# A change to a kernel

A Trainium2 kernel in raw Bass. Each change is traced through the code before it is run; then its result is given, and at the end why.

## The inputs

From the reference program:

~~~python
D_MODEL = 1024
BATCH = 1
SEQ = 512
DEPTH = 1
D_MIX = D_MODEL
SB_HEAD_DIM = 64
D_SB = D_MIX // 2
SB_HEADS = D_SB // SB_HEAD_DIM
BLOCK_Q = 128
D_LRU = D_MIX // 4
LRU_BLOCKS = 4
LRU_BLOCK = D_LRU // LRU_BLOCKS
LRU_CONV_WIDTH = 4
LRU_C = 8.0
D_CONF = D_MIX // 4
CONF_CONV_WIDTH = 31
D_IN = 3 * D_SB + 2 * D_LRU + 2 * D_CONF
N_GROUPS = 4
EXPERTS_PER_GROUP = 8
N_EXPERTS = N_GROUPS * EXPERTS_PER_GROUP
TOP_K_FINE = 2
D_EXPERT = D_MODEL // 2
MOE_BLOCK = 256
EPS = 1e-6
CTX_LEN = 256
GRID_W = 64
MIX_W = D_MODEL
F_W = MIX_W // 2
F_GROUPS = 4
F_GROUP_W = F_W // F_GROUPS
DN_W = MIX_W - F_W
DN_HEADS = 4
DK = DN_W // DN_HEADS
DV = DN_W // DN_HEADS
QK_W = DN_HEADS * DK
V_W = DN_HEADS * DV
CONV_CH = 2 * QK_W + V_W
W_IN = F_W + CONV_CH + V_W + 4 * DN_HEADS
CONV_K = 3
CHUNK = 64
N_EXPERTS_2 = N_GROUPS * EXPERTS_PER_GROUP
TOP_K = 2
D_EXPERT_2 = D_MODEL // 2
MOE_BLOCK_2 = 128
_drawn_inputs = setup_inputs
def setup_inputs(seed=0):
    out = dict(first_inputs(seed))
    for name, value in second_inputs(seed + 1).items():
        if name != "x":
            out[name + "_2"] = value
    return out
def setup_inputs(seed=0):
    import zlib
    import numpy as np
    out = dict(_drawn_inputs(seed))
    spreads = {}
    factors = {'lru_ba': 8.0,
     'lru_bx': 6.032,
     'conf_ln_b': 3.786,
     'conf_pw_b': 2.976,
     'ctx_2': 8.0,
     'c_ctx_2': 8.0,
     'b_mod_2': 6.599,
     'norm1_g_2': 8.0,
     'onorm_g_2': 8.0,
     'norm2_g_2': 8.0,
     'b_group_2': 8.0,
     'b_router_2': 8.0,
     'final_g_2': 2.84}
    for name, (base, spread) in spreads.items():
        noise = np.random.default_rng([zlib.crc32(name.encode()), seed]).standard_normal(out[name].shape)
        drawn = base * np.exp(spread * noise) if base else spread * noise
        out[name] = jnp.asarray(drawn.astype(out[name].dtype))
    for name, factor in factors.items():
        out[name] = (out[name] * factor).astype(out[name].dtype)
    return out
~~~

## The kernel

This version passes the check below. Parts that the changes do not touch are left out, as marked.

~~~python
from contextlib import ExitStack
import concourse.bass as bass
from concourse import mybir
ALU = mybir.AluOpType
ACT = mybir.ActivationFunctionType
F32 = mybir.dt.float32
I32 = mybir.dt.int32
U32 = mybir.dt.uint32
AX = mybir.AxisListType.X
P = 128
T = 512
D = 1024
KD = D // P
TT = T // P
HD = 64
NH = 8
CTX = 256
TC = CTX // P
NE = 32
NG = 4
EG = NE // NG
DE = 512
CAP = 64
NOV = 2 * T // CAP - 1
# ... lines 25 to 34 left out
NB = [len(b) for b in BLOCKS]
# ... lines 36 to 38 left out
NBLK = [n + NOV for n in NB]
# ... lines 40 to 42 left out
NOWHERE = 8192.0
# ... lines 44 to 46 left out
LN_EXP = "natural_log_exp_and_others"
RING = 6
NR = NG + NE
PARAMS = [
    ("g1", KD), ("gq", 1), ("gk", 1), ("lcw", 2 * CW), ("lcb", 2), ("lba", 2), ("lbx", 2), ("lam", 2),
# ... lines 52 to 60 stand in the diff
for _name, _width in PARAMS:
# ... lines 62 to 64 left out
class Banks:
    def __init__(self, banks, full, free):
        self.banks, self.full, self.free, self.names = banks, full, free, []
    def deal(self, pe, name):
        n = len(self.names)
        if n >= len(self.banks):
            pe.wait_ge(self.free, n - len(self.banks) + 1)
        self.names.append(name)
        return self.banks[n % len(self.banks)]
    def at(self, name):
        return self.names.index(name) + 1
    def bank(self, name):
        return self.banks[self.names.index(name) % len(self.banks)]
def build(nc, a, out):
    with ExitStack() as ctx:
# ... lines 80 to 82 left out
        def S(name):
            if name not in sems:
                sems[name] = ctx.enter_context(nc.semaphore(name))
            return sems[name]
# ... lines 87 to 89 left out
        arena = sb("arena", [P, 6 * UNIT])
        par = sb("par", [P, NPAR])
        mats = sb("mats", [P, len(MATS), P])
        rw = sb("rw", [P, 2, KD, NR])
# ... lines 94 to 102 left out
        M = {n: mats[:, i, :] for i, n in enumerate(MATS)}
        def pcol(name, j=0, w=1):
            c = PCOL[name][0] + j
            return par[:, c:c + w]
        def area(slot, at, n):
            o = slot * UNIT + at
            return arena[:, o:o + n]
        def chunks(ap, w):
            return ap.rearrange("p (c n) -> p c n", n=w)
        def bc(ap, axis, shape):
            return ap.unsqueeze(axis).to_broadcast(shape)
# ... lines 114 to 119 left out
        eps, one, gq8, lam8, lamt = small(1), small(1), small(1), small(2), small(4)
        ssq, rstd, cs = small(4), small(4), small(2 * KD)
        mAn, mBn, mAp, mBp = small(KD), small(KD), small(KD), small(KD)
        aX, aC = small(KD), small(KD)
        mc = chunks(small(8 * KD), KD)
        MC = ["x0", "x1", "x3", "x4", "x3p", "x4p", "c0", "c1"]
# ... lines 126 to 129 left out
        slots_any = smalli[0:CAP, 0:54]
        homes_any = smalli[:, 54:108]
# ... lines 132 to 136 left out
        V = Banks(psum[0:4], S("full_v"), S("free_v"))
        C = Banks(psum[4:8], S("full_s"), S("free_s"))
# ... lines 139 to 154 left out
        U_K, U_Q, U_V, U_FX, U_Z, U_DFT = range(U_F, U_F + 6)
# ... lines 156 to 161 left out
        def unit(u, rows=KD):
# ... lines 163 to 226 left out
        lr, li, lt_, la = (chunks(area(4, 1024 * i, 1024), T) for i in range(4))
# ... lines 228 to 234 stand in the diff
        sg = [area(5, 512 * i, 512) for i in range(2)]
# ... lines 236 to 239 left out
        def route(n, w=None):
            o = rt[0]
            rt[0] += n
            assert rt[0] <= 4096
            ap = area(5, o, n)
            return chunks(ap, w) if w else ap
        lg = route(TT * NR, NR)
# ... lines 247 to 265 stand in the diff
        hT0 = chunks(area(0, 0, 4096), T)
        wkc, wvc = (chunks(area(i, 0, 4096), 512) for i in (0, 2))
        hTc = chunks(area(3, 0, 2048), CTX)
# ... lines 269 to 293 left out
        y2f, y2o = chunks(area(2, 0, 2048), T), zT
# ... lines 295 to 306 left out
        AB = slot(U_V, 0, 4096).rearrange("p (s g n) -> p s g n", s=TT, g=4)
# ... lines 308 to 312 left out
        TORDER = (1, 2, 0, 3)
# ... lines 314 to 321 left out
        def hd(ap, h):
            return ap[:, P * h:P * h + P]
# ... lines 324 to 338 left out
        def _(pe):
# ... lines 340 to 344 left out
            def colsum(banks, name, mat, tiles, ready, val, n=T):
                b = banks.deal(pe, name)
                pe.wait_ge(S(ready), val)
# ... lines 348 to 350 left out
            def feature(banks, name, w, col, ap, n=T):
                b = banks.deal(pe, name)
                for k in range(KD):
# ... lines 354 to 373 stand in the diff
                    mm = pe.matmul(hd(b, h), lhs(h) if callable(lhs) else hd(lhs, h),
                                   rhs(h) if callable(rhs) else hd(rhs, h), start=True, stop=True)
# ... lines 376 to 378 left out
            def context():
# ... lines 380 to 385 left out
                for k in range(KD):
                    r = 64 * (k % 2)
                    mm = pe.matmul(b[r:r + 16, 0:CTX], gw[:, k, :], hTc[:, k, :], start=(k < 2), stop=(k >= KD - 2),
                                   skip_group_check=True)
# ... lines 390 to 641 left out
            for h in range(NH):
# ... lines 643 to 645 left out
                if h + 2 < NH:
# ... lines 647 to 657 stand in the diff
                        if last:
                            mm.then_inc(V.full, 1)
                    if n == 0:
                        pe.wait_ge(S("outA_ready"), 4)
                        for t in range(TT):
                            part(t, range(4, 8), False)
                            if t == 1:
                                pe.wait_ge(S("o_taken"), NH // 2)
                                colsum(C, "ss_a", M["ones"], [sqA[:, k, :] for k in range(4)], "sq_y", 8)
                        pe.wait_ge(S("outA_ready"), 8)
# ... lines 668 to 684 stand in the diff
# ... lines 685 to 689 left out
                def gate_up(n):
# ... lines 691 to 696 left out
                    for c in range(KD):
                        x = xTs[u][:, CAP * c:CAP * c + CAP]
                        pe.matmul(GU[0:CAP, :], x, wg_[:, c, :], start=(c == 0), stop=(c == KD - 1),
                                  skip_group_check=True)
# ... lines 701 to 748 left out
                with nc.tensor.Fori(0, (NOV + 1) // 2) as i:
                    for q in range(2):
                        with pe.If(n_over > i * 2 + q):
# ... lines 752 to 774 left out
                            for c in range(4):
                                x = hTs[0][:, CAP * c:CAP * c + CAP]
                                pe.matmul(Y[0:CAP, :], x, wd_[:, c, 0:512], start=(c == 0), stop=(c == 3),
                                          skip_group_check=True)
                                mm = pe.matmul(Y[CAP:2 * CAP, :], x, wd_[:, c, 512:1024], start=(c == 0),
                                               stop=(c == 3), skip_group_check=True)
# ... lines 781 to 798 stand in the diff
                                       start=(s == 0), stop=(s == TT - 1))
                mm.then_inc(V.full, 1)
                if m:
# ... lines 802 to 808 left out
                    for i, name in enumerate(("rbase", "rcap")):
                        pe.matmul(b[:, NE * i:NE * i + NE], pcol(name)[0:NE].to_broadcast([NE, P]),
                                  of_rank[0:NE, 0:NE], start=True, stop=True)
# ... lines 812 to 821 stand in the diff
# ... lines 822 to 833 left out
            for k in range(KD):
# ... lines 835 to 840 stand in the diff
# ... lines 841 to 991 left out
# ... lines 992 to 1013 stand in the diff
        def _(sp):
# ... lines 1015 to 1030 left out
            def load_held(j):
                sp.dma_start(held[j], expert_weights[1][j][HELD]).then_inc(S("ctx_w"), 16)
# ... lines 1033 to 1068 left out
            sp.dma_start(x_tok, a["x"].rearrange("(t p) d -> p t d", p=P)).then_inc(S("x_again"), 16)
            def experts(m):
                load_e(m, 4)
# ... lines 1072 to 1088 stand in the diff
                expert = {}
                for off in range(6, len(STREAM[m])):
                    j, p = STREAM[m][off]
                    if m and j == 0:
                        expert[p] = sp.value_load(ordt[0:1, RANK[p]:RANK[p] + 1], min_val=0, max_val=NE - 1)
                    load_e(m, off, expert.get(p))
                beyond_y = S(f"beyond_y{m}")
                sp.wait_ge(S("routed"), m + 1)
                n_over = sp.value_load(ovt[0:1, NOV:NOV + 1], min_val=0, max_val=NOV)
                with nc.sync.Fori(0, (NOV + 1) // 2) as i:
                    for q in range(2):
                        with sp.If(n_over > i * 2 + q):
                            settle(sp, beyond_y, i * 2 + (q + 1))
                            e = sp.value_load(ovt[0:1, bass.ds(i * 2 + q, 1)], min_val=0, max_val=NE - 1)
                            for j, w in enumerate(expert_weights[m]):
                                src = w[bass.ds(e, 1)].rearrange("e p c n -> (e p) c n")
                                u = U_MOE[m] + len(STREAM[m]) + 3 * q + j
                                sp.dma_start(unit(u, src.shape[1]), src).then_inc(S(f"beyond_w{m}{q}"), 16)
                settle(sp, beyond_y, n_over + 2)
# ... lines 1108 to 1156 left out
            sp.dma_start(m5row, modd[0:1, 5 * D:6 * D].partition_broadcast(P)).then_inc(S("rows"), 16)
            sp.dma_start(b5row, a["bmod"][:, 5 * D:6 * D].partition_broadcast(P)).then_inc(S("rows"), 16)
            sp.dma_start(fgrow, a["fg"].partition_broadcast(P)).then_inc(S("rows"), 16)
# ... lines 1160 to 1163 left out
            sp.wait_ge(S("out1"), 16 * 2)
# ... lines 1165 to 1171 stand in the diff
                def gather(n):
# ... lines 1173 to 1185 left out
                        .then_inc(S(f"stored{u}"), 16)
# ... lines 1187 to 1194 stand in the diff
                n_over = pool.value_load(ovt[0:1, NOV:NOV + 1], min_val=0, max_val=NOV)
# ... lines 1196 to 1244 left out
        def _(act):
            def chain(ins):
                chained[0] += 1
                ins.then_inc(S("act_chain"), 1)
                act.wait_ge(S("act_chain"), chained[0])
            chained = [0]
            A = act.activation
            def take(name, banks=C):
                act.wait_ge(banks.full, banks.at(name))
                return banks.bank(name)
# ... lines 1255 to 1421 left out
            for h in range(NH):
# ... lines 1423 to 1426 left out
                for b, w in ((0, 512), (1, 512), (2, 256)):
                    A(wb[h % 2][:, 512 * b:512 * b + w], z[b][:, 0:w], ACT.Exp).then_inc(S("w_raw"), 1)
# ... lines 1429 to 1431 left out
                    squared(h // 2 - 2)
# ... lines 1433 to 1452 stand in the diff
                act.wait_ge(S("fine"), m + 1)
                A(ev, dv, ACT.Exp).then_inc(S("fine_exp"), 1)
                n0 = BASE[m]
                def take_y(n):
                    q = n % 2
                    act.wait_ge(S("y_done"), n0 + n + 1)
                    positive(act, S(f"stored{q}"), 16 * ((n0 + n) // 2))
                    A(ys[q], Y[:, :], ACT.Copy).then_inc(S("y_taken"), 1)
                def step(n, beside):
                    q = n % 2
                    act.wait_ge(S("gu_done"), n0 + n + 1)
                    positive(act, S("h_done"), n0 + n - 1)
                    A(sg[q][CAP:2 * CAP, :], GU[0:CAP, :], ACT.Silu).then_inc(S("silu_done"), 1)
                    next(beside, None)
                    if n:
                        take_y(n - 1)
                    act.wait_ge(S("ht_done"), n0 + n + 1)
                    A(hTs[q], HT[:, 0:4 * CAP], ACT.Copy).then_inc(S("hts_ready"), 1)
                beside = iter(()) if m else context()
                for n in range(NB[m]):
                    step(n, beside)
                    next(beside, None)
                take_y(NB[m] - 1)
                for _ in beside:
                    pass
                baton = S(f"beyond{m}")
                act.wait_ge(S("routed"), m + 1)
                act.wait_ge(S("stored0"), 16 * ((n0 + NB[m]) // 2))
                n_over = act.value_load(ovt[0:1, NOV:NOV + 1], min_val=0, max_val=NOV)
                with nc.scalar.Fori(0, NOV) as i:
                    with act.If(n_over > i):
                        act.wait_ge(baton, i * 8 + 20)
                        A(sg[0][CAP:2 * CAP, :], GU[0:CAP, :], ACT.Silu).then_inc(baton, 1)
                        act.wait_ge(baton, i * 8 + 23)
                        A(hTs[0], HT[:, 0:4 * CAP], ACT.Copy).then_inc(baton, 1)
# ... lines 1488 to 1496 stand in the diff
                if t < TT:
# ... lines 1498 to 1500 left out
                    A(rstd[:, t:t + 1], rstd[:, t:t + 1], ACT.Exp, scale=-0.5).then_inc(S("rms_ready"), 1)
                if t:
                    for half in range(2):
                        b = take(f"turnX{t - 1}{half}")
                        for j in range(4):
                            k = 4 * half + j
                            ins = A(hT0[:, k, P * (t - 1):P * t], hd(b, j), ACT.Identity, scale=aX[:, k:k + 1],
                                    bias=mc[:, MC.index("x0"), k:k + 1])
# ... lines 1509 to 1608 left out
# ... lines 1609 to 1616 stand in the diff
# ... lines 1617 to 1619 left out
                A(rstd[:, t:t + 1], ssq[:, t:t + 1], ACT.Sqrt, bias=eps, scale=1.0 / D).then_inc(S("rms4"), 1)
        @block.vector
        def _(dve):
            chained = [0]
            def chain(ins):
                chained[0] += 1
                ins.then_inc(S("dve_chain"), 1)
                dve.wait_ge(S("dve_chain"), chained[0])
            def take(name, banks=V):
                dve.wait_ge(banks.full, banks.at(name))
                return banks.bank(name)
            def own(name, banks=V):
                dve.wait_ge(banks.free, banks.at(name))
            def thin(name, n, sizes, buf):
                at = 0
                for i, size in enumerate(sizes):
                    b = take(f"{name}T{i}")
                    o = buf[0:n, at:at + size]
                    chain(CP(o, b[64:64 + n, 0:size]))
                    TTo(o, b[0:n, 0:size], o, ALU.add).then_inc(V.free, 1)
                    at += size
# ... lines 1641 to 1821 left out
            def qk_norm(n):
# ... lines 1823 to 1828 stand in the diff
            STT(lt_, lt_, -2.0, ld, ALU.mult, ALU.mult).then_inc(S("lru_q"), 1)
            TTo(li, li, xconv, ALU.mult)
            at = 0
            for n, more in enumerate((0, 5, 4, 5, 7, 7, 7, 7)):
                if n == 4:
                    modulation(0, 5)
                CP(qk[:, n, :], take(f"qk{n}")[:, :]).then_inc(V.free, 1)
# ... lines 1836 to 1888 left out
# ... lines 1889 to 1914 stand in the diff
                chain(TTo(oh, lc, bc(cm, 2, [P, TT, NG]), ALU.is_equal))
# ... lines 1916 to 1922 left out
                for t in range(TT):
# ... lines 1924 to 1932 stand in the diff
                TTo(dv, v8[:, :, 1], v8[:, :, 0], ALU.subtract).then_inc(S("fine"), 1)
# ... lines 1934 to 1938 left out
                io = bc(pcol("io32", 0, NE), 1, [P, TT, NE])
# ... lines 1940 to 1945 stand in the diff
# ... lines 1946 to 1958 left out
                if m:
# ... lines 1960 to 1970 left out
# ... lines 1971 to 1983 stand in the diff
# ... lines 1984 to 1995 left out
                TTo(m1, m1, sm, ALU.mult)
# ... lines 1997 to 2017 stand in the diff
# ... lines 2018 to 2026 left out
                def step(n):
                    q = n % 2
# ... lines 2029 to 2043 stand in the diff
# ... lines 2044 to 2054 left out
                with nc.vector.Fori(0, NOV) as i:
                    with dve.If(n_over > i):
# ... lines 2057 to 2063 left out
                        ins.then_inc(baton, 1)
# ... lines 2065 to 2078 stand in the diff
            CP(mBp, mc[:, MC.index("x3p"), :]).then_inc(S("gains"), 1)
            dve.wait_ge(S("gains"), 2)
# ... lines 2081 to 2083 left out
            for t in range(TT + 1):
                if t < TT:
                    dve.wait_ge(S(f"y_in{t}"), 16 + 32)
                    o = x_tok[:, t, :]
# ... lines 2088 to 2094 stand in the diff
                dve.wait_ge(S("root2"), i_ + 1)
                o = q2[:, n, :] if n < 4 else k2[:, n - 4, :]
                STT(o, co[i_ % 4], P ** -0.5 if n < 4 else 1.0, rootn[i_ % 2], ALU.mult, ALU.mult)\
# ... lines 2098 to 2103 stand in the diff
                    CP(gt[:, xs_], take("gates")[:, 0:16 * TT].rearrange("p (t n) -> p t n", n=16)).then_inc(V.free, 1)
# ... lines 2105 to 2107 left out
                    STT(gtot[:, xs_], gcum[:, xs_], -1.0, gcum[:, xs_], ALU.mult, ALU.min).then_inc(S("gate_neg"), 1)
                    dve.wait_ge(S("gate_ln"), 2)
                    chain(STT(gval[:, xs_], gcum[:, xs_], 0.0, gtot[:, xs_], ALU.max, ALU.add))
                    TTo(gval[:, xs_], gval[:, xs_], bc(nega, 1, [P, TT, 8]), ALU.mult).then_inc(S("gval"), 1)
# ... lines 2112 to 2262 left out
            for n in range(2):
                for i, t in enumerate(TORDER):
# ... lines 2265 to 2274 stand in the diff
                if t < TT:
# ... lines 2276 to 2299 left out
    return np.concatenate([np.broadcast_to(m[n], (P, P)).astype(np.float32) for n in MATS], axis=1)
# ... lines 2301 to 2314 left out
def kernel(**inputs):
# ... lines 2316 to 2324 left out
    def rows(v):
        return np.broadcast_to(v.reshape(1, -1), (P, v.size))
    def taps(w):
        return w.reshape(w.shape[0], -1, P).transpose(2, 1, 0).reshape(P, -1)
    parts = {
# ... lines 2330 to 2340 left out
        "dtb": rows(i["dt_bias_2"][0]), "alog": rows(i["a_log_2"][0]),
# ... lines 2342 to 2353 stand in the diff
    def down_rows(v):
        return np.concatenate([np.asarray(v, f32), np.zeros(P - len(v), f32)])[:, None]
    parts.update(keyr=rows(ahead), keyc=down_rows(ahead), iop=down_rows(by_e),
                 rbase=down_rows([CAP * FIRSTB[1][p] for p in at_rank]),
                 rcap=down_rows([CAP * (2 if p in TWICE_AT else 1) for p in at_rank]))
# ... lines 2359 to 2392 left out
~~~

## The check

Each version is built for the chip and then run in the instruction-level simulator with its race detector on. The run must end, and the outputs must be finite and agree with the reference within bounds. A version can fail by a data race, a semaphore race, a deadlock, NaN or inf, wrong values, a read of memory that it has not written, or a refusal by the build. The simulator fills memory that was never written with NaN and refuses most reads of bytes that still belong to an earlier tile.

## Change 1, to the kernel above

~~~diff
--- before.py
+++ after.py
@@ -52,9 +52,9 @@
     ("dww", 2 * FW), ("dwb", 2), ("lng", 2), ("lnb", 2), ("pwb", 2), ("gout", KD),
     ("g2n", KD), ("g2p", KD), ("h1n", KD), ("h2n", KD), ("h2p", KD), ("onorm", 1),
     ("cvec", 2 * KD), ("cw2", 12 * 9), ("rbias", NR), ("dtb", 8), ("alog", 8),
-    ("io32", NE), ("base0", NE), ("base1", NE), ("io4", NG), ("io15", NOV), ("bmc", 8 * KD), ("tokf", 2 * TT),
+    ("io32", NE), ("base0", NE), ("base1", NE), ("io4", NG), ("io15", NOV), ("bmc", 8 * KD), ("tokg", 2 * TT), ("toks", 2 * TT),
     ("io64", CAP), ("slot0", max(NBLK) + 1), ("keyr", NE), ("keyc", 1), ("iop", 1), ("rbase", 1), ("rcap", 1),
-    ("e16", 16), ("halfc", 1), ("gone", max(NBLK)),
+    ("e16", 16), ("halfc", 1),
 ]
 PCOL = {}
 NPAR = 0
@@ -228,7 +228,7 @@
         ld = chunks(area(5, 1024, 1024), T)
         x_tok = chunks(area(1, 0, 4096), D)
         xn_tok = chunks(area(2, 0, 4096), D)
-        hT3 = chunks(area(3, 0, 4096), T)
+        hT3 = chunks(area(4, 0, 4096), T)
         xg = [area(4, 1024 * i, 1024)[0:CAP] for i in range(2)]
         xTs = [area(4, 2048 + 512 * i, 512) for i in range(2)]
         hb = [area(4, 3072 + 512 * i, 512)[0:CAP] for i in range(2)]
@@ -247,19 +247,21 @@
         t16, oh, ex = route(16, NG), route(16, NG), route(16, NG)
         cm, mn, gi, wg = route(4), route(4), route(4), route(4)
         fs, v8, eidf, eid = route(32, EG), route(32, 8), route(8, 2), route(8, 2)
-        m1, m2, pick, rk, sm = (route(TT * NE, NE) for _ in range(5))
+        m1, m2, rk, sm = (route(TT * NE, NE) for _ in range(4))
+        pick_all = route(TT * NE)
+        pick = chunks(pick_all, NE)
         cnt, nov, ove, b1 = route(NE), route(NE), route(NE), route(NE)
         by_rank, of_rank, bc_row, key = (area(4, 2560 + 64 * i, 64) for i in range(4))
         dv, ev, den, s12 = route(4), route(4), route(4), route(8)
         ovf = route(16)
         fm = area(4, 0, NE * TT).rearrange("p (t g e) -> p t g e", t=TT, g=NG)
-        at_block = [chunks(area(4, 1024, 2 * TT * (n + 1)), n + 1) for n in NBLK]
-        in_block = [chunks(area(4, 1536, 2 * TT * n), n) for n in NBLK]
+        at_block = [chunks(area(4, 3072, 2 * TT * (n + 1)), n + 1) for n in NBLK]
+        from_block = [chunks(area(4, 1536, 2 * TT * (n + 1)), n + 1) for n in NBLK]
+        over = area(4, 256, NE * (T // CAP - 1)).rearrange("p (e j) -> p e j", e=NE)
         in_place = chunks(area(4, 2048, 2 * TT * CAP), CAP)
         place = route(2 * TT)
-        vacant, folded = (route(max(NBLK)) for _ in range(2))
-        logitsT = area(4, 3072, T)
-        ovc = area(4, 512, NOV * NE)[0:1].rearrange("p (i e) -> p i e", e=NE)
+        steps_ = route(max(NBLK))
+        ovc = area(4, 3520, NOV * NE)[0:1].rearrange("p (i e) -> p i e", e=NE)
         yg = [[area(2 - 2 * (t // 2), 2048 * (t % 2) + 1024 * k, 1024) for k in range(2)] for t in range(TT)]
         m5row, fgrow, b5row = area(3, 0, D), area(3, D, D), area(4, 0, D)
         fin = [area(3, 2048 + D * i, D) for i in range(2)]
@@ -354,20 +356,6 @@
                     mm = pe.matmul(b[:, 0:n], w[:, k, col:col + P], ap[:, k, :],
                                    start=(k == 0), stop=(k == KD - 1))
                 mm.then_inc(banks.full, 1)
-            def thin(name, n, w, sources, buf):
-                for i, (h, size) in enumerate(sources):
-                    b = V.deal(pe, f"{name}T{i}")
-                    for k in range(KD):
-                        r = 64 * (k % 2)
-                        mm = pe.matmul(b[r:r + n, 0:size], w[:, k, :], h[:, k, :], start=(k < 2), stop=(k >= KD - 2),
-                                       skip_group_check=True)
-                    mm.then_inc(V.full, 1)
-                b = V.deal(pe, name)
-                pe.wait_ge(V.free, V.at(f"{name}T{len(sources) - 1}"))
-                for t in range(sum(size for _, size in sources) // P):
-                    mm = pe.matmul(b[:, n * t:n * t + n], buf[0:n, P * t:P * t + P], M["ident"][0:n, 0:n],
-                                   start=True, stop=True)
-                mm.then_inc(V.full, 1)
             def four(banks, name, si, lhs, rhs):
                 b = banks.deal(pe, f"{name}{si}")
                 for h in range(4):
@@ -647,11 +635,42 @@
                     scores(h + 2)
             values(NH - 1)
             pe.wait_ge(S("w_raw"), 3 * NH)
+            def turn_tile(m, t):
+                pe.wait_ge(V.free, V.at(f"out{'AB'[m]}1{t}"))
+                for half in range(2):
+                    b = C.deal(pe, f"turn{m}{t}{half}")
+                    for j in range(4):
+                        k = 4 * half + j
+                        mm = pe.transpose(hd(b, j), x_tok[:, t, P * k:P * k + P], M["ident"])
+                    mm.then_inc(C.full, 1)
+            def logit_tile(m, t):
+                b = V.deal(pe, f"logits{m}{t}")
+                pe.wait_ge(C.free, C.at(f"turn{m}{t}1"))
+                for k in range(KD):
+                    mm = pe.matmul(b[:, 0:NR], hT3[:, k, P * t:P * t + P], rw[:, m, k, :], start=(k == 0),
+                                   stop=(k == KD - 1))
+                mm.then_inc(V.full, 1)
+            def with_tokens(m, order, part):
+                t0, t1, t2, t3 = order
+                part(t0)
+                part(t1)
+                turn_tile(m, t0)
+                part(t2)
+                turn_tile(m, t1)
+                logit_tile(m, t0)
+                turn_tile(m, t2)
+                part(t3)
+                logit_tile(m, t1)
+                turn_tile(m, t3)
+                logit_tile(m, t2)
+                logit_tile(m, t3)
             def project():
                 for n in range(2):
                     w = use(U_OUT + n)
-                    banks = [V.deal(pe, f"outA{n}{t}") for t in range(TT)]
+                    banks = [None if n else V.deal(pe, f"outA0{t}") for t in range(TT)]
                     def part(t, ks, last):
+                        if n:
+                            banks[t] = V.deal(pe, f"outA1{t}")
                         for k in ks:
                             mm = pe.matmul(banks[t][:, :], yT(k)[:, P * t:P * t + P], w[:, k, :],
                                            start=(k == 4), stop=(last and k == ks[-1]), skip_group_check=True)
@@ -668,17 +687,9 @@
                         for t in range(TT):
                             part(t, range(4), True)
                     else:
-                        for t in range(TT):
-                            part(t, (4, 5, 6, 7, 0, 1, 2, 3), True)
+                        with_tokens(0, range(TT), lambda t: part(t, (4, 5, 6, 7, 0, 1, 2, 3), True))
                     used(U_OUT + n, V, f"outA{n}{TT - 1}")
             project()
-            def turn(tag, ready):
-                pe.wait_ge(S(ready), TT)
-                for k in range(KD):
-                    b = C.deal(pe, f"{tag}{k}")
-                    for t in range(TT):
-                        mm = pe.transpose(b[:, P * t:P * t + P], xn_tok[:, t, P * k:P * k + P], M["ident"])
-                    mm.then_inc(C.full, 1)
             def experts(m):
                 n0, last = BASE[m], NB[m] - 1
                 def turn_x(n):
@@ -781,18 +792,12 @@
                             mm.then_inc(beyond_y, 1)
                             settle(pe, baton, at + 9)
             def moe(m):
-                turn(f"turn{m}_", f"xn{m}")
-                pe.wait_ge(C.free, C.at(f"turn{m}_{KD - 1}"))
-                thin(f"logits{m}", NR, rw[:, m], [(hT3, T)], logitsT)
                 b = V.deal(pe, f"rank{m}")
                 pe.wait_ge(S("picked"), m + 1)
-                for t in range(TT):
-                    for s in range(t + 1):
-                        pe.matmul(b[:, NE * t:NE * t + NE], M["lt"] if s == t else M["ones"], pick[:, s, :],
-                                  start=(s == 0), stop=(s == t))
+                pe.matmul(b[:, 0:NE * TT], M["lt"], pick_all, start=True, stop=False, skip_group_check=True)
                 for s in range(TT):
-                    mm = pe.matmul(b[:, NE * TT:NE * TT + NE], M["ones"], pick[:, s, :],
-                                   start=(s == 0), stop=(s == TT - 1))
+                    mm = pe.matmul(b[:, NE * (s + 1):NE * TT + NE], M["ones"], pick_all[:, 0:NE * (TT - s)], start=False,
+                                   stop=(s == TT - 1), skip_group_check=True)
                 if m:
                     for s in range(TT):
                         mm = pe.matmul(b[0:NE, NE * TT + NE:NE * TT + NE + 1], pick[:, s, :], M["ones"][:, 0:1],
@@ -812,10 +817,16 @@
                     pe.matmul(b[0:1, 2 * NE:3 * NE], pcol("iop")[0:NE], of_rank[0:NE, NE:2 * NE],
                               start=True, stop=True).then_inc(V.full, 1)
                 b = V.deal(pe, f"slots{m}")
-                pe.wait_ge(S("placed"), m + 1)
+                pe.wait_ge(S("placed"), 2 * m + 1)
+                for c in range(2 * TT):
+                    mm = pe.matmul(b[0:CAP, 0:NBLK[m] + 1], in_place[:, c, :], from_block[m][:, c, :],
+                                   start=(c == 0), stop=(c == 2 * TT - 1))
+                mm.then_inc(V.full, 1)
+                b = V.deal(pe, f"spots{m}")
+                pe.wait_ge(S("placed"), 2 * m + 2)
                 for c in range(2 * TT):
                     for r in (0, CAP):
-                        mm = pe.matmul(b[r:r + CAP, 0:NBLK[m]], in_place[:, c, :], in_block[m][:, c, :],
+                        mm = pe.matmul(b[r:r + CAP, 0:NBLK[m] + 1], in_place[:, c, :], at_block[m][:, c, :],
                                        start=(c == 0), stop=(c == 2 * TT - 1), skip_group_check=True)
                 mm.then_inc(V.full, 1)
                 experts(m)
@@ -835,6 +846,12 @@
                 r = 64 * (k % 2)
                 mm = pe.matmul(b[r:r + 16, :], gw[:, k, :], hT0[:, k, :], start=(k < 2), stop=(k >= KD - 2),
                                skip_group_check=True)
+            mm.then_inc(V.full, 1)
+            b = V.deal(pe, "shift")
+            pe.wait_ge(S("gains"), 2)
+            for k in range(KD):
+                mm = pe.matmul(b[:, 0:NR], mBn[:, k:k + 1].to_broadcast([P, P]), rw[:, 1, k, :], start=(k == 0),
+                               stop=(k == KD - 1))
             mm.then_inc(V.full, 1)
             def gate_columns():
                 b = V.deal(pe, "gates")
@@ -992,22 +1009,27 @@
             turn_o(1)
             for n in range(2):
                 w = use(U_OUT2 + n)
-                banks = {t: V.deal(pe, f"outB{n}{t}") for t in TORDER}
+                banks = {t: None if n else V.deal(pe, f"outB0{t}") for t in TORDER}
+                def part(t, ks):
+                    if n:
+                        banks[t] = V.deal(pe, f"outB1{t}")
+                    for k in ks:
+                        y = y2f[:, k, P * t:P * t + P] if k < 4 else y2o[:, k - 4, P * t:P * t + P]
+                        mm = pe.matmul(banks[t][:, :], y, w[:, k, :], start=(k == 0), stop=(k == KD - 1),
+                                       skip_group_check=True)
+                    if ks[-1] == KD - 1:
+                        mm.then_inc(V.full, 1)
                 if n == 0:
                     pe.wait_ge(V.free, V.at("dft3"))
-                for t in TORDER:
-                    for k in range(4):
-                        pe.matmul(banks[t][:, :], y2f[:, k, P * t:P * t + P], w[:, k, :], start=(k == 0), stop=False,
-                                  skip_group_check=True)
-                if n == 0:
+                    for t in TORDER:
+                        part(t, range(4))
                     turn_o(2)
                     turn_o(3)
-                for i, t in enumerate(TORDER):
-                    pe.wait_ge(S("outB_ready"), i + 1)
-                    for k in range(4):
-                        mm = pe.matmul(banks[t][:, :], y2o[:, k, P * t:P * t + P], w[:, 4 + k, :], start=False,
-                                       stop=(k == 3), skip_group_check=True)
-                    mm.then_inc(V.full, 1)
+                    for i, t in enumerate(TORDER):
+                        pe.wait_ge(S("outB_ready"), i + 1)
+                        part(t, range(4, KD))
+                else:
+                    with_tokens(1, TORDER, lambda t: part(t, range(KD)))
                 used(U_OUT2 + n, V, f"outB{n}{TORDER[-1]}")
             moe(1)
         @block.sync
@@ -1072,17 +1094,19 @@
                 load_e(m, 5)
                 if m == 0:
                     sp.dma_start(wkc, cols(a["w_in_2"], 2)).then_inc(S("ctx_w"), 16)
-                for t in range(TT):
-                    sp.wait_ge(S(f"xn{m}"), t + 1)
+                if m == 0:
+                    sp.wait_ge(V.full, V.at(f"outA1{TT - 1}"))
+                    sp.dma_start(hTc, a["ctxT"].rearrange("(c p) t -> p c t", p=P)).then_inc(S("ctx_in"), 16)
+                else:
+                    sp.wait_ge(V.free, V.at(f"outB1{TORDER[-1]}"))
+                    load_held(1)
+                for i, t in enumerate(TORDER if m else range(TT)):
+                    sp.wait_ge(S(f"xn{m}"), i + 1)
                     sp.dma_start(xnd[m][P * t:P * t + P, :], xn_tok[:, t, :]).then_inc(S("xn_out"), 16)
                 if m == 0:
-                    sp.wait_ge(V.full, V.at("logits0T0"))
-                    sp.dma_start(hTc, a["ctxT"].rearrange("(c p) t -> p c t", p=P)).then_inc(S("ctx_in"), 16)
                     sp.wait_ge(S("xn_out"), 16 * TT)
                     sp.dma_start(wvc, cols(a["w_in_2"], 3)).then_inc(S("ctx_w"), 16)
                 if m:
-                    sp.wait_ge(V.full, V.at("logits1T0"))
-                    load_held(1)
                     sp.wait_ge(S("xn_out"), 16 * TT * 2)
                     load_held(2)
                     sp.wait_ge(S("ordered"), 1)
@@ -1165,7 +1189,7 @@
         @block.gpsimd
         def _(pool):
             def experts(m):
-                pool.wait_ge(S("homes_in"), m + 1)
+                pool.wait_ge(V.free, V.at(f"slots{m}"))
                 pool.wait_ge(S("xn_out"), 16 * TT * (m + 1))
                 n0 = BASE[m]
                 halves = yd[m].rearrange("r (h n) -> (r h) n", h=2)
@@ -1187,8 +1211,8 @@
                 for n in range(NB[m] + 4):
                     if n < NB[m]:
                         gather(n)
-                    if n == 0:
-                        pool.wait_ge(V.free, V.at(f"slots{m}"))
+                    if n == 4:
+                        pool.wait_ge(V.free, V.at(f"spots{m}"))
                     if n >= 4:
                         scatter(n - 4)
                 baton = S(f"beyond{m}")
@@ -1433,20 +1457,16 @@
             squared(2)
             squared(3)
             take_root("ss_a", root_a, 512)
-            def norm_tok(ready, squares=xn_tok):
-                for t in range(TT):
-                    ready(t)
-                    ins = A(squares[:, t, :], x_tok[:, t, :], ACT.Square, accum_out=ssq[:, t:t + 1])
-                    chain(ins)
-                A(rstd, ssq, ACT.Sqrt, bias=eps, scale=1.0 / D).then_inc(S("rms_ready"), 1)
-            def turned(tag, dst, gain, shift):
-                for k in range(KD):
-                    b = take(f"{tag}{k}")
-                    if shift is None:
-                        A(dst[:, k, :], b[:, :], ACT.Copy, scale=gain[:, k:k + 1]).then_inc(C.free, 1)
-                    else:
-                        A(dst[:, k, :], b[:, :], ACT.Identity, scale=gain[:, k:k + 1],
-                          bias=shift[:, k:k + 1]).then_inc(C.free, 1)
+            def tokens(m, order):
+                act.preload_act_table_set(LN_EXP)
+                for t in order:
+                    act.wait_ge(V.free, V.at(f"out{'AB'[m]}1{t}"))
+                    chain(A(xn_tok[:, order[-1], :], x_tok[:, t, :], ACT.Square, accum_out=ssq[:, t:t + 1]))
+                    for half in range(2):
+                        A(hT3[:, 4 * half:4 * half + 4, P * t:P * t + P], chunks(take(f"turn{m}{t}{half}")[:, :], P),
+                          ACT.Copy).then_inc(C.free, 1)
+                    chain(A(rstd[:, t:t + 1], ssq[:, t:t + 1], ACT.Ln, bias=eps, scale=1.0 / D))
+                    A(rstd[:, t:t + 1], rstd[:, t:t + 1], ACT.Exp, scale=-0.5).then_inc(S("rms_ready"), 1)
             def experts(m):
                 act.wait_ge(S("coarse"), m + 1)
                 A(ex, ex, ACT.Exp).then_inc(S("coarse_exp"), 1)
@@ -1488,9 +1508,7 @@
                         act.wait_ge(S(f"beyond_y{m}"), i + 3)
                         A(ys[0], Y[:, :], ACT.Copy).then_inc(baton, 1)
                         settle(act, S(f"beyond_st{m}"), (i + 1) * 16)
-            norm_tok(lambda t: act.wait_ge(V.free, V.at(f"outA1{t}")))
-            act.wait_ge(S("gains"), 1)
-            turned("turn0_", hT3, mAn, None)
+            tokens(0, range(TT))
             experts(0)
             act.preload_act_table_set(LN_EXP)
             for t in range(TT + 1):
@@ -1609,8 +1627,7 @@
             o_root(3)
             o_turned(2)
             o_turned(3)
-            norm_tok(lambda t: act.wait_ge(V.free, V.at(f"outB1{TORDER[-1]}")))
-            turned("turn1_", hT3, mAn, mBn)
+            tokens(1, TORDER)
             experts(1)
             for t in range(TT):
                 act.wait_ge(S("x4_ready"), t + 1)
@@ -1823,6 +1840,8 @@
                 dve.wait_ge(C.free, C.at(f"ss_qk{n}"))
                 STT(qk[:, n, :], qk[:, n, :], gq8 if n < 4 else pcol("gk"), root[:, n % 2, :], ALU.mult, ALU.mult)\
                     .then_inc(S("qk_ready"), 1)
+            dve.wait_ge(S("parts1"), 16 * 4)
+            TTo(rw[:, 0], rw[:, 0], bc(pcol("g2n", 0, KD), 2, [P, KD, NR]), ALU.mult)
             dve.wait_ge(S("lru_ta"), 2)
             chain(TS(ld, lt_, -1.0, 1.0, ALU.mult, ALU.add))
             chain(dve.reciprocal(ld, ld))
@@ -1889,26 +1908,38 @@
             taken(3)
             dve.wait_ge(C.free, C.at("ss_a"))
             y_norm(root_a, range(4))
+            CP(mAp, pcol("g2p", 0, KD)).then_inc(S("gains"), 1)
+            dve.wait_ge(S("mod_cols"), 16 * 8)
+            chain(TTo(mc, mc, chunks(pcol("bmc", 0, 8 * KD), KD), ALU.add))
+            for name, o in (("x1", aX), ("c1", aC)):
+                STT(o, mc[:, MC.index(name), :], 1.0, pcol("h1n", 0, KD), ALU.add, ALU.mult)
+            def normed(m, order, i):
+                dve.wait_ge(S("rms_ready"), 2 * TT * m + i + 1)
+                t = order[i]
+                TS(xn_tok[:, t, :], x_tok[:, t, :], rstd[:, t:t + 1], None, ALU.mult).then_inc(S(f"xn{m}"), 1)
+            def logit(m, order, i):
+                t = order[i]
+                b = take(f"logits{m}{t}")
+                dve.wait_ge(S("rms_ready"), 2 * TT * m + i + 1)
+                if m:
+                    STT(lg[:, t, :], b[:, 0:NR], rstd[:, t:t + 1], pcol("rbias", 0, NR), ALU.mult, ALU.add)\
+                        .then_inc(V.free, 1)
+                else:
+                    TS(lg[:, t, :], b[:, 0:NR], rstd[:, t:t + 1], None, ALU.mult).then_inc(V.free, 1)
             dve.wait_ge(S("x_again"), 16)
             for n in range(2):
                 for t in range(TT):
                     o = x_tok[:, t, 512 * n:512 * n + 512]
+                    if n and t == TT - 1:
+                        logit(0, range(TT), 0)
                     TTo(o, take(f"outA{n}{t}")[:, :], o, ALU.add).then_inc(V.free, 1)
-            def norm_tok(i, m):
-                dve.wait_ge(S("rms_ready"), i)
-                chain(dve.reciprocal(rstd, rstd))
-                for t in range(TT):
-                    TS(xn_tok[:, t, :], x_tok[:, t, :], rstd[:, t:t + 1], None, ALU.mult).then_inc(S(f"xn{m}"), 1)
-            def experts(m):
+                    if n and t:
+                        normed(0, range(TT), t - 1)
+            def experts(m, order):
                 gain, shift = mAp, (mBp if m else None)
-                thin(f"logits{m}", NR, [T], logitsT)
-                b = take(f"logits{m}")
-                L3 = b[:, 0:TT * NR].rearrange("p (t n) -> p t n", n=NR)
-                if m:
-                    TTo(lg, L3, bc(pcol("rbias", 0, NR), 1, [P, TT, NR]), ALU.add).then_inc(V.free, 1)
-                else:
-                    CP(lg, L3).then_inc(V.free, 1)
-                own(f"logits{m}")
+                for i in range(1, TT):
+                    logit(m, order, i)
+                own(f"logits{m}{order[-1]}")
                 lc = lg[:, :, 0:NG]
                 chain(dve.tensor_reduce(cm, lc, AX, ALU.max))
                 TTo(ex, lc, bc(cm, 2, [P, TT, NG]), ALU.subtract).then_inc(S("coarse"), 1)
@@ -1924,9 +1955,7 @@
                     ins = TTo(fm[:, t], lg[:, t, NG:NR].rearrange("p (g e) -> p g e", g=NG),
                               bc(oh[:, t, :], 2, [P, NG, EG]), ALU.mult)
                 chain(ins)
-                for t in range(TT):
-                    ins = dve.tensor_reduce(fs[:, t, :], fm[:, t].rearrange("p g e -> p e g"), AX, ALU.add)
-                chain(ins)
+                chain(dve.tensor_reduce(fs, fm.rearrange("p t g e -> p t e g"), AX, ALU.add))
                 for t in range(TT):
                     ins = dve.max(out=v8[:, t, :], in_=fs[:, t, :])
                 chain(ins)
@@ -1940,6 +1969,7 @@
                 TTo(m1, io, bc(eid[:, :, 0], 2, [P, TT, NE]), ALU.is_equal)
                 chain(TTo(m2, io, bc(eid[:, :, 1], 2, [P, TT, NE]), ALU.is_equal))
                 TTo(pick, m1, m2, ALU.add).then_inc(S("picked"), 1)
+                normed(m, order, TT - 1)
                 dve.wait_ge(S("fine_exp"), m + 1)
                 chain(TS(den, ev, 1.0, None, ALU.add))
                 chain(dve.reciprocal(den, den))
@@ -1971,13 +2001,10 @@
                     dve.sem_inc(V.free, 1)
                     home = bc_row[:, 0:NE]
                     chain(TTo(key[:, 0:NE], cnt, bc_row[:, NE:2 * NE], ALU.subtract))
-                    chain(TS(nov, key[:, 0:NE], 0.0, None, ALU.is_gt))
-                    for j in range(1, T // CAP - 1):
-                        chain(STT(nov, key[:, 0:NE], float(CAP * j), nov, ALU.is_gt, ALU.add))
-                else:
-                    chain(TS(nov, cnt, float(CAP), None, ALU.is_gt))
-                    for j in range(2, T // CAP):
-                        chain(STT(nov, cnt, float(CAP * j), nov, ALU.is_gt, ALU.add))
+                many = key[:, 0:NE] if m else cnt
+                o3 = [P, NE, T // CAP - 1]
+                chain(TTo(over, bc(many, 2, o3), bc(pcol("slot0", 1 - m, T // CAP - 1), 1, o3), ALU.is_gt))
+                chain(dve.tensor_reduce(nov, over, AX, ALU.add))
                 chain(dve.tensor_tensor_scan(out=ove, data0=M["ones"][:, 0:NE], data1=nov, initial=0.0,
                                              op0=ALU.mult, op1=ALU.add))
                 chain(TTo(b1, ove, nov, ALU.subtract))
@@ -1997,21 +2024,31 @@
                 chain(TTo(m2, m2, sm, ALU.mult))
                 dve.tensor_reduce(s12[:, 0:TT], m1, AX, ALU.add)
                 chain(dve.tensor_reduce(s12[:, TT:2 * TT], m2, AX, ALU.add))
-                nblk, at_, in_ = NBLK[m], at_block[m], in_block[m]
+                nblk, at_, from_ = NBLK[m], at_block[m], from_block[m]
                 at3 = [P, 2 * TT, nblk + 1]
                 chain(TTo(at_, bc(s12, 2, at3), bc(pcol("slot0", 0, nblk + 1), 1, at3), ALU.is_ge))
                 dve.tensor_reduce(place, at_, AX, ALU.add)
-                chain(TTo(in_, at_[:, :, 0:nblk], at_[:, :, 1:nblk + 1], ALU.subtract))
-                TTo(in_, in_, bc(pcol("tokf", 0, 2 * TT), 2, [P, 2 * TT, nblk]), ALU.mult)
+                chain(TTo(from_, at_, bc(pcol("tokg", 0, 2 * TT), 2, at3), ALU.mult))
                 chain(STT(place, place, -float(CAP), s12, ALU.mult, ALU.add))
                 TTo(in_place, bc(pcol("io64", 0, CAP), 1, [P, 2 * TT, CAP]), bc(place, 2, [P, 2 * TT, CAP]), ALU.is_equal)\
                     .then_inc(S("placed"), 1)
+                TTo(at_, at_, bc(pcol("toks", 0, 2 * TT), 2, at3), ALU.mult).then_inc(S("placed"), 1)
+                b = take(f"slots{m}")
+                step_ = steps_[:, 0:nblk]
+                chain(CP(step_[0:CAP], b[0:CAP, 0:nblk]))
+                chain(TTo(step_[0:CAP], step_[0:CAP], b[0:CAP, 1:nblk + 1], ALU.subtract))
+                TS(slots_any[:, 0:2], step_[0:CAP, 0:2], NOWHERE, T - 1.0, ALU.add, ALU.min)
+                TS(slots_any[:, 2:nblk], step_[0:CAP, 2:nblk], NOWHERE, None, ALU.add).then_inc(V.free, 1)
                 chain(TTo(ovc, bc(ove[0:1], 1, [1, NOV, NE]), bc(pcol("io15", 0, NOV)[0:1], 2, [1, NOV, NE]), ALU.is_le))
                 chain(dve.tensor_reduce(ovf[0:1, 0:NOV], ovc, AX, ALU.add))
                 CP(ovf[0:1, NOV:NOV + 1], ove[0:1, NE - 1:NE])
                 chain(TS(ovf[0:1, 0:NOV], ovf[0:1, 0:NOV], float(NE - 1), None, ALU.min))
                 CP(ovt, ovf[0:1, 0:NOV + 1]).then_inc(S("routed"), 1)
                 dve.sem_inc(S(f"beyond{m}"), 17)
+                b = take(f"spots{m}")
+                chain(CP(step_, b[:, 0:nblk]))
+                chain(TTo(step_, step_, b[:, 1:nblk + 1], ALU.subtract))
+                TS(homes_any[:, 0:nblk], step_, 2.0, pcol("halfc"), ALU.mult, ALU.add).then_inc(V.free, 1)
                 n0 = BASE[m]
                 def affine_x(n):
                     q = n % 2
@@ -2029,15 +2066,6 @@
                     dve.wait_ge(S("silu_done"), n0 + n + 1)
                     positive(dve, S("ht_done"), n0 + n - 1)
                     TTo(hb[q], sg[q][CAP:2 * CAP, :], GU[CAP:2 * CAP, :], ALU.mult).then_inc(S("h_done"), 1)
-                b = take(f"slots{m}")[:, 0:nblk]
-                e_, w_ = vacant[:, 0:nblk], folded[:, 0:nblk]
-                STT(e_, b, 0.5, pcol("gone", 0, nblk), ALU.is_lt, ALU.mult)
-                chain(TS(w_, b, T + 0.5, -float(T), ALU.is_gt, ALU.mult))
-                chain(STT(w_, w_, -1.0, e_, ALU.add, ALU.add))
-                TTo(slots_any[:, 0:nblk], w_[0:CAP], b[0:CAP], ALU.add).then_inc(S("homes_in"), 1)
-                chain(TS(e_, b, 0.5, NOWHERE, ALU.is_lt, ALU.mult))
-                chain(STT(e_, b, 2.0, e_, ALU.mult, ALU.add))
-                TS(homes_any[:, 0:nblk], e_, pcol("halfc"), None, ALU.add).then_inc(V.free, 1)
                 dve.wait_ge(S("gains"), 1 + 2 * m)
                 affine_x(0)
                 beside = iter(()) if m else context()
@@ -2065,14 +2093,7 @@
                         dve.wait_ge(baton, i * 8 + 21)
                         TTo(hb[0], sg[0][CAP:2 * CAP, :], GU[CAP:2 * CAP, :], ALU.mult).then_inc(baton, 1)
                         settle(dve, baton, i * 8 + 25)
-            norm_tok(1, 0)
-            CP(mAp, pcol("g2p", 0, KD))
-            CP(mAn, pcol("g2n", 0, KD)).then_inc(S("gains"), 1)
-            dve.wait_ge(S("mod_cols"), 16 * 8)
-            chain(TTo(mc, mc, chunks(pcol("bmc", 0, 8 * KD), KD), ALU.add))
-            for name, o in (("x1", aX), ("c1", aC)):
-                STT(o, mc[:, MC.index(name), :], 1.0, pcol("h1n", 0, KD), ALU.add, ALU.mult)
-            experts(0)
+            experts(0, range(TT))
             for g, name, o in (("h2n", "x4", mAn), ("h2p", "x4p", mAp)):
                 STT(o, mc[:, MC.index(name), :], 1.0, pcol(g, 0, KD), ALU.add, ALU.mult)
             CP(mBn, mc[:, MC.index("x3"), :])
@@ -2088,7 +2109,7 @@
                     chain(STT(o, yg2[t][0], w12[:, t:t + 1], o, ALU.mult, ALU.add))
                     STT(o, yg2[t][1], w12[:, TT + t:TT + t + 1], o, ALU.mult, ALU.add).then_inc(S("x2_ready"), 1)
                 if t:
-                    dve.wait_ge(S("rms_ready"), 1 + t)
+                    dve.wait_ge(S("rms_ready"), TT + t)
                     TS(xn2[:, t - 1, :], x_tok[:, t - 1, :], rstd[:, t - 1:t], None, ALU.mult).then_inc(S("xn2"), 1)
             def norm2(n):
                 i_ = QKV.index(n)
@@ -2098,6 +2119,8 @@
                     .then_inc(S("norm2x"), 1)
             xs_ = slice(TC, TC + TT)
             thin("gates", 16, [T], gatesT)
+            TTo(pcol("rbias", 0, NR), take("shift")[:, 0:NR], pcol("rbias", 0, NR), ALU.add).then_inc(V.free, 1)
+            TTo(rw[:, 1], rw[:, 1], bc(mAn, 2, [P, KD, NR]), ALU.mult)
             for i in range(12):
                 n = QKV[i]
                 if i == 1:
@@ -2265,10 +2288,12 @@
                     o = x_tok[:, t, 512 * n:512 * n + 512]
                     chain(TTo(mixt[i % 2], take(f"outB{n}{t}")[:, :], g2row[:, 512 * n:512 * n + 512], ALU.mult))
                     TTo(o, mixt[i % 2], o, ALU.add).then_inc(V.free, 1)
-            own(f"outB1{TORDER[-1]}")
-            norm_tok(2 + TT, 1)
+                    if n and i == TT - 2:
+                        logit(1, TORDER, 0)
+            for i in range(TT - 1):
+                normed(1, TORDER, i)
             dve.sem_inc(S("gains"), 1)
-            experts(1)
+            experts(1, TORDER)
             dve.wait_ge(S("rows"), 48)
             chain(TTo(m5row, m5row, b5row, ALU.add))
             for t in range(TT + 1):
@@ -2342,12 +2367,12 @@
         "io32": rows(np.arange(NE, dtype=f32)), "base0": rows(CAP * np.arange(NE, dtype=f32)),
         "base1": rows(CAP * (NE - 1 - np.arange(NE, dtype=f32))), "io4": rows(np.arange(NG, dtype=f32)),
         "io15": rows(np.arange(NOV, dtype=f32)),
-        "tokf": np.arange(1, 2 * T + 1, dtype=f32).reshape(2 * TT, P).T, "slot0": rows(CAP * np.arange(max(NBLK) + 1, dtype=f32)),
+        "tokg": np.tile(np.arange(T, dtype=f32).reshape(TT, P), (2, 1)).T - NOWHERE,
+        "toks": np.arange(2 * T, dtype=f32).reshape(2 * TT, P).T - NOWHERE, "slot0": rows(CAP * np.arange(max(NBLK) + 1, dtype=f32)),
         "io64": rows(np.arange(CAP, dtype=f32) - CAP),
     }
     parts["e16"] = np.tile(np.eye(16, dtype=f32), (8, 1))
-    parts["halfc"] = np.repeat(np.array([-2.0, -1.0], f32), CAP)[:, None]
-    parts["gone"] = rows(np.array([1.0, 1.0] + [NOWHERE] * (max(NBLK) - 2), f32))
+    parts["halfc"] = np.repeat(np.array([0.0, 1.0], f32), CAP)[:, None] + 2 * NOWHERE
     by_e = np.arange(NE, dtype=f32)
     ahead = np.where(by_e < FIXED, 65536.0 * (FIXED - by_e), -by_e).astype(f32)
     at_rank = [RANK.index(r) for r in range(NE)]
~~~

### Trace

1. Hunks in order.
- PARAMS: `tokf` and `gone` leave; `tokg` and `toks` enter.
- `hT3` moves from area 3 to area 4. `over`, `from_block`, `at_block` and `ovc` are placed in area 4; `vacant`, `folded` and `logitsT` go; `pick_all` and `steps_` come.
- PE: `thin` and `turn` are replaced by `turn_tile`, `logit_tile` and `with_tokens`; `outA1`/`outB1` are dealt lazily.
- PE rank becomes five matmuls. `slots` splits into `slots` and `spots`, with `placed` counted twice per layer. `shift` is added.
- SP: new waits for `hTc`, `load_held(1)` and the `xn` order.
- Pool: `homes_in` becomes V.free at `slots`; scatter waits on `spots`.
- ACT: `tokens` replaces `norm_tok` and `turned`.
- DVE: gains are folded into `rw`; `normed` and `logit` are added, with new overflow and slot arithmetic.
- Host: new `tokg`, `toks` and `halfc`.

2. V bank order, layer 0. `with_tokens` deals outA10, outA11, outA12, logits00, outA13, logits01, logits02, logits03. DVE takes outA10, 11, 12; at `n and t == TT - 1` it runs `logit(0, range(TT), 0)`, then outA13, and `experts` takes logits 1 to 3. The free increments have the same order as the deals. Layer 1 deals outB11, outB12, outB10, logits11, outB13, and so on; DVE takes the logit after the outB add at `i == TT - 2`, which is outB10. These orders match.

3. Could the interleaving lock up? DVE at t=1 waits in `normed` for rms_ready 1. ACT needs turn00{0,1}; PE issues them after part(1), needing only V.free of outA10, already given. At t=2, outA12 follows turn 0 on PE, and rms 2 needs turn 1, behind part(2). At t=3, logits00 needs C.free of turn001, given by ACT; outA13 follows turn 2, which needs outA12's free, given. Normed 2 needs rms 3, hence turn 2. Turn 3 needs outA13's free. No cycle. Layer 1 has fewer DVE waits, since three `normed` calls follow the loop.

4. rms_ready counts. tokens(0) gives 1 to 4, the middle norm 5 to 8, tokens(1) 9 to 12. The waits are i+1, `TT + t` (5..8) and 8+i+1. They agree. In ACT, Square and Ln are chained before their readers, and Square, Copy, Ln and Exp follow a LN_EXP preload.

5. xn_tok as Square's scratch. ACT writes only tile `order[-1]` = 3 in both layers; DVE writes tile 3 only after the fourth rms_ready. In layer 1 PE still reads `y2f` = area(2, 0, 2048), while tile 3 begins at 3072; tiles 1, 2, 0 are written after DVE took all outB1 banks. In layer 0 the previous ACT code already wrote xn_tok tiles after each outA1 free, while later parts could run.

6. Folding the gain. Layer 0: `rw[:,0]` is multiplied by g2n by DVE long before the outA1 frees that PE waits for, so PE sees it. Layer 1: logits = rstd·x·(mAn·rw) + mBn·rw + rbias. `shift` waits gains 2, whose increment sits on the CP after the mBn CP, on a strict FIFO engine. Its output is the same sum on every partition. DVE takes `shift` first and only then multiplies `rw[:,1]`, so the old weights are read. The load of `rw` behind `parts1` is left out.

7. The `gains` count: CP(mAp) gives 1, CP(mBp) 2, `sem_inc` 3; `affine_x` waits 1 and 3. The removed mAn copy had `turned` as its reader, which is gone too. The `mod_cols` wait now stands before the outA takes. Could its DMA stand behind something needing DVE? DVE already waited for it before experts(0), so it cannot lie behind SP's `routed` wait or Pool's first wait in experts(0); its issue line is left out.

8. Rank. The first matmul fills columns 0..127 with `lt`, start=True. s=0 adds ones·pick[0..3] to columns 32..159; s=1 adds pick[0..2] to 64..159; s=3 adds pick[0] to 128..159. Tile t receives all earlier tiles and block 4 the total. Columns 128..159 are first met without start; the Trainium skill's PSUM page states that a first_mm clears bits over the whole 2 KiB bank, so s=0 overwrites there. Right.

9. Area 4 layout. The 54-column `slots_any` bounds NBLK at 54: `from_block` ends at 1536+440=1976, below in_place at 2048; in_place ends at 2560, the four 64-wide buffers at 2816; at_block runs 3072 to at most 3512; ovc 3520 to 4000. over 256..480 is clear of fm 0..128. fm is first written after `own` of the last logits, so PE has finished with hT3.

10. The early gather. Pool starts after V.free at `slots` and fills xg, 0..2047: fm, over and from_block are dead there. PE's `spots` still reads in_place and at_block, above 2047, and ovc sits at 3520. xTs and hb are refilled only after DVE has taken `spots`. The in-place scaling of at_ races nothing, because `slots` reads from_block.

11. `placed`: increments 1, 2 then 3, 4; PE waits 2m+1 and 2m+2. Pool's `spots` wait precedes scatter(0) at n=4, and DVE reaches `spots` without Pool.

12. Index arithmetic. place lies in -64..-1, matching io64. Column n minus n+1 isolates block n: tok-8192, plus NOWHERE gives tok. Vacant gives 8192, or 511 in the first two blocks, so both xg buffers get real rows. Partial sums stay below about 54·8192 = 442368, under 2^24, hence exact. Homes: 2(idx-8192)+16384+h = 2·idx+h; vacant 16384, beyond 2048 rows as the old 8190 was.

13. `over`. Layer 0 uses slot0 from column 1: 64..448, as the old j=1..7. Layer 1 starts at 0: 0..384, as before. The fs reduction has three free dims, legal. Area 5 shrinks by one max(NBLK) row.

14. Early writes into shared areas. hT3 (area 4) and lg (area 5) are now written while PE may still run parts 2 and 3 on `yT` or `zT`. The LRU buffers in area 4 are visible and DVE-ordered before outA; the homes of yT, zT, g2row and mixt are left out. The new hTc wait, V.full at outA13, covers PE's reads before area 3 is filled. No printed line shows an overlap.

15. Weighing. Orders, counts, layouts and arithmetic all closed. The riskiest new access is the gather into xg beside `spots`, closed by V.free at `slots` and by at_block at 3072. The remainder is the unseen tenants of areas 4 and 5 during the output projections. A pass is forecast; a data race there would be the alternative.

Verdict before the run: it passes the check (chance of passing: 75 in 100).

### Result

The version passed the check. It also gave the right result on a Trainium2 chip.

## Why change 1 passed

A near version failed with a data race:

~~~text
RaceCondition: Single-core race (core 0)
WRITE(arena) without proper synchronization with prior op READ(arena) which is PE instruction #3372, but this WRITE is only synchronized with PE instructions through #3369.
Prior Instruction I-4582 :  PE Matmult out=[dt.float32@bank0_set:[[512, 128], [1, 512]]] in=[dt.float32@ring_set+21504:[[24576, 128], [1, 512]], dt.float32@arena_set+9216:[[24576, 128], [1, 128]]] start_tensor_calc=False stop_tensor_calc=False tile_size=(128, 128) tile_position=(0, 0) 
[cut]
~~~

From that version to this one:

~~~diff
--- before.py
+++ after.py
@@ -2289,8 +2289,8 @@
                     chain(TTo(mixt[i % 2], take(f"outB{n}{t}")[:, :], g2row[:, 512 * n:512 * n + 512], ALU.mult))
                     TTo(o, mixt[i % 2], o, ALU.add).then_inc(V.free, 1)
-                    if n and i:
-                        normed(1, TORDER, i - 1)
                     if n and i == TT - 2:
                         logit(1, TORDER, 0)
+            for i in range(TT - 1):
+                normed(1, TORDER, i)
             dve.sem_inc(S("gains"), 1)
             experts(1, TORDER)
~~~

In layer 1 the projection reads `y2f = area(2, 0, 2048)`, which starts where `xn_tok = area(2, 0, 4096)` does. Arena words 8192 to 10239 are therefore also `xn_tok` tiles 0 and 1. `part(t, ks)` reads column block t of every k, so the matmuls for t = 0 at k = 2 and k = 3 (from 9216 and 9728) read inside tile 1 (9216 to 10239).

The near version called `normed(1, TORDER, i - 1)` inside the add loop. At i = 1 it writes tile `TORDER[0]` = 1, after outB12 was taken and `rms_ready` reached 9. That wait covers `turn_tile(1, 1)`, which PE issues just before `part(0)`. The message's read at arena+9216, weights at ring+21504 (5·4096 + 2·512), is the t = 0, k = 2 matmul. It is #3372, three after #3369, likely the last transpose of that turn. The printed part of the message does not name the writer, but the two versions differ only in where `normed` is called, so the write is that of `normed`.

Here `for i in range(TT - 1): normed(1, TORDER, i)` follows the loop, behind `take` of all four `outB1` banks. The Trainium skill says matmuls complete in program order, so those full counts cover every projection read. ACT's early scratch is tile `order[-1]` = 3, from 11264, outside `y2f`. The rule comes from code and message.

The trace in hindsight. The forecast was right, and step 5 decided it: it noted `y2f` under `xn_tok` and that "tiles 1, 2, 0 are written after DVE took all outB1 banks". Step 15 ranked another access, xg beside `spots`, as riskiest, though the near failure lay in step 5's place.

Step 14 is false in part: lg is not written while "PE may still run parts 2 and 3". `logit_tile(m, t0)` follows part(t2) on PE, so only the fourth part can still run; for hT3 the words hold.

Steps 6, 7 and 14 rested on left-out lines (the `rw` load, the `mod_cols` DMA, the homes of yT and zT). Step 5 closed layer 0 by the earlier code, with yT unprinted. The checker reported no conflict there; the chip run shows only a right result.

To carry over. When a normalisation is moved in among the tiles of a projection, compare its destination words with every operand that the remaining tiles' matmuls read: a tile's own bank being full does not cover a k-major operand whose later column blocks lie in the same words.
